# A change to a kernel

A Trainium2 kernel in Tile for eight cores. Each change is traced through the code before it is run; then its result is given, and at the end why.

## The inputs

From the reference program:

~~~python
D_MODEL = 1024
BATCH = 1
SEQ = 512
DEPTH = 1
CHUNK = 64
MIX_WIDTH = D_MODEL
LRU_WIDTH = MIX_WIDTH // 2
ATT_WIDTH = MIX_WIDTH - LRU_WIDTH
LRU_BLOCKS = 8
LRU_BLOCK_W = LRU_WIDTH // LRU_BLOCKS
CONV_W = 4
LRU_C = 8.0
ATT_HEADS = 8
ATT_HEAD_DIM = ATT_WIDTH // ATT_HEADS
Q_BLOCK = 128
D_FF = -(-8 * D_MODEL // (3 * 256)) * 256
IN_COLS = 2 * LRU_WIDTH + 3 * ATT_WIDTH
EPS = 1e-6
CONV_WIDTH = D_MODEL // 2
CONV_GROUPS = 8
CONV_K = 3
ATTN_HEADS = 8
HEAD_DIM = 64
ATTN_WIDTH = ATTN_HEADS * HEAD_DIM
N_BRANCH = 2
FFN_HIDDEN = 2816
FFN_CONV_K = 3
IN_SPLITS = (CONV_WIDTH, CONV_WIDTH, CONV_WIDTH, ATTN_WIDTH, ATTN_WIDTH, ATTN_WIDTH, ATTN_HEADS, N_BRANCH * D_MODEL)
IN_WIDTH = sum(IN_SPLITS)
_drawn_inputs = setup_float32
def setup_float32(seed=0):
    out = dict(first_inputs(seed))
    for name, value in second_inputs(seed + 1).items():
        if name != "x":
            out[name + "_2"] = value
    return out
def setup_float32(seed=0):
    import zlib
    import numpy as np
    out = dict(_drawn_inputs(seed))
    spreads = {}
    factors = {'b_rg': 8.0,
     'b_ig': 8.0,
     'norm_mix_g_2': 2.859,
     'b_gate_2': 8.0,
     'norm_ffn_g_2': 12.461,
     'norm_f_g_2': 7.704}
    for name, (base, spread) in spreads.items():
        noise = np.random.default_rng([zlib.crc32(name.encode()), seed]).standard_normal(out[name].shape)
        drawn = base * np.exp(spread * noise) if base else spread * noise
        out[name] = __import__('jax').numpy.asarray(drawn.astype(out[name].dtype))
    for name, factor in factors.items():
        out[name] = (out[name] * factor).astype(out[name].dtype)
    return out
def setup_inputs():
    return {k: jnp.asarray(v).astype(jnp.bfloat16) for k, v in setup_float32(0).items()}
~~~

## The kernel

This version passes the check below. Parts that the changes do not touch are left out, as marked.

~~~python
import concourse.bass as bass
from concourse import mybir
AF = mybir.ActivationFunctionType
OP = mybir.AluOpType
AX = mybir.AxisListType
BF = mybir.dt.bfloat16
F32 = mybir.dt.float32
GROUPS = [list(range(8))]
EPS = 1e-6
def input_shard_spec():
    return {"x": (None, ("core_a", "core_b", "hbm"), None)}
def kernel(tc, ins, outs):
    nc = tc.nc
    with tc.sbuf_pool(name="sb", bufs=1) as sb, tc.sbuf_pool(name="wk", bufs=2) as wk, \
            tc.psum_pool(name="pp", bufs=7) as pp, tc.psum_pool(name="pw", bufs=1) as pw:
        Kernel(tc, nc, ins, outs[0], sb, wk, pp, pw).run()
class Kernel:
    def __init__(self, tc, nc, ins, out, sb, wk, pp, pw):
        self.tc, self.nc, self.ins, self.out = tc, nc, ins, out
        self.sb, self.wk, self.pp, self.pw = sb, wk, pp, pw
        self.nwarm = 0
    def ps(self, name):
        return self.pp.tile([128, 512], F32, name=name, tag="ps")
    def warm(self, n, rhs=None):
        rhs = self.pt[:] if rhs is None else rhs
        cols = 1
        for d in rhs.shape[1:]:
            cols *= d
        p = self.pw.tile([128, 512], F32, name=f"warm{self.nwarm}", tag="warm")
        self.nwarm += 1
        for _ in range(n):
# ... lines 32 to 38 stand in the diff
        return self.wk.tile(shape, dt, name=name, tag=tag)
    def consts(self):
        nc = self.nc
        g = nc.gpsimd
        self.ident = self.t([128, 128], BF, "ident")
        g.memset(self.ident[:], 0.0)
        g.affine_select(out=self.ident[:], in_=self.ident[:], pattern=[[-1, 128]], compare_op=OP.not_equal,
                        fill=1.0, base=0, channel_multiplier=1)
        self.ones = self.t([128, 128], BF, "ones")
        g.memset(self.ones[:], 1.0 / 1024)
# ... lines 49 to 80 left out
    def loads(self):
        nc, ins = self.nc, self.ins
        S = nc.sync
        self.xin = self.t([64, 1024], BF, "xin")
        S.dma_start(out=self.xin[:], in_=ins["x"][0])
        self.voff = {}
        va = self.t([8, 128], BF, "va")
# ... lines 88 to 133 stand in the diff
            self.tc.add_manual_dep(d.ins, after.ins.name,
                                   mybir.DependencyInfo(mybir.DependencyClass.Sync, mybir.DependencyReason.DATA),
                                   reason="pace")
        return d
    def build_stream(self):
# ... lines 139 to 144 stand in the diff
            def get():
                if name not in W:
                    W[name] = self.t(shape, BF, name, tag=tag or name)
                return W[name]
# ... lines 149 to 172 stand in the diff
        g = tile("w2", [128, 8, 5, 64])
        gv = tile("wvf", [128, 8, 65])
        for i, b in enumerate((0, 3, 1, 4)):
            add(lambda g=g, i=i: g()[:, :, i, :], w[:, :, bass.ds(pid * 64 + b * 512, 64)])
        add(lambda: gv()[:, :, 0:64], w[:, :, bass.ds(pid * 64 + 5 * 512, 64)])
        add(lambda: gv()[:, :, 64:65], w[:, :, bass.ds(pid + 3072, 1)])
        add(lambda g=g: g()[:, :, 4, :], w[:, :, bass.ds(pid * 64 + 2 * 512, 64)])
        g = tile("w2g", [128, 8, 256])
        add(lambda g=g: g()[:, 0:4], w[:, 0:4, bass.ds(pid * 256 + 3080, 256)])
        add(lambda g=g: g()[:, 4:8], w[:, 4:8, bass.ds(pid * 256 + 3080, 256)])
# ... lines 183 to 190 stand in the diff
        nc = self.nc
        p = self.ps("vpa")
        nc.tensor.matmul(p[:, 0:8], self.va[:], self.ident[0:8, 0:8], start=True, stop=True)
        self.vta = self.t([128, 8], F32, "vta")
        nc.vector.tensor_copy(self.vta[:], p[:, 0:8])
    def vec_l(self):
        nc = self.nc
        p = self.ps("vpl")
        for h in range(2):
# ... lines 200 to 224 stand in the diff
        return ap.unsqueeze(2).to_broadcast([128, 8, 64])
    def bc_t(self, ap):
        return ap.unsqueeze(1).to_broadcast([128, 8, 64])
    def small(self, name):
        return self.w([128, 64], F32, name, "small")
    def rsqrt(self, p, out, name):
        nc = self.nc
        n = p.shape[0]
        l = self.small(name + "l")[0:n, 0:p.shape[1]]
        nc.scalar.activation(l, p, AF.Ln, bias=self.epst[0:n, 0:1])
        nc.scalar.activation(out, l, AF.Exp, scale=-0.5)
    def norm(self, x3, g, ones, name):
        nc = self.nc
        sq = [self.w([128, 4, 64], BF, f"{name}sq{i}", f"sq{i}") for i in range(2)]
        nc.scalar.activation(sq[0][:], x3[:, 0:4, :], AF.Square)
        nc.vector.tensor_tensor(sq[1][:], x3[:, 4:8, :], x3[:, 4:8, :], op=OP.mult)
        p = self.ps(name + "ms")
# ... lines 242 to 248 stand in the diff
        hs = []
        for i in range(4):
            h = self.w([128, 2, 64], BF, f"{name}h{i}", f"h{i}")
            nc.vector.tensor_tensor(h[:], xg[:, 2 * i:2 * i + 2, :], r[:].unsqueeze(1).to_broadcast([128, 2, 64]),
                                    op=OP.mult)
            hs.append(h)
        return hs
    def residual(self, xo, xn, po, g, name, scale=None):
        nc = self.nc
        hs, sq = [], []
        for i in range(2):
            h4 = slice(4 * i, 4 * i + 4)
            if scale is None:
                nc.vector.tensor_tensor(xn[:, h4], xo[:, h4], po[i], op=OP.add)
            else:
                nc.vector.scalar_tensor_tensor(xn[:, h4], po[i], scale, xo[:, h4], op0=OP.mult, op1=OP.add)
            for q in (2 * i, 2 * i + 1):
                h = self.w([128, 2, 64], BF, f"{name}h{q}", f"h{q}")
                nc.vector.tensor_tensor(h[:], xn[:, 2 * q:2 * q + 2],
                                        g[:, 2 * q:2 * q + 2].unsqueeze(2).to_broadcast([128, 2, 64]), op=OP.mult)
                hs.append(h)
# ... lines 270 to 280 left out
    def gather(self, hs, name, buf, r=None):
# ... lines 282 to 285 left out
        R = None
        if r is not None:
            R = self.t([128, 8, r.shape[1]], F32, f"{name}R", tag="R")
            pairs.append((R[:], r[:]))
        self.sends(pairs, repeat="R p f -> S p R f")
        return (lambda k: hall[k // kq][:, :, (k % kq) * 64:(k % kq) * 64 + 64]), R
    def sends(self, pairs, **kw):
        outs = [o for o, _ in pairs]
        with self.tc.collective(replica_groups=GROUPS, shared_outs=outs, sems=len(pairs)) as cc:
            incs = [cc.remote_dma_broadcast_einops(o, i, remote_sem=cc.sems[n], **kw) for n, (o, i) in enumerate(pairs)]
            for n, (o, _) in enumerate(pairs):
                cc.wait_inc(cc.sems[n], incs[n], acquire=[o])
# ... lines 298 to 301 left out
    def proj(self, p, hk, lhs, ks, M=128):
        for k in ks:
            mm = self.nc.tensor.matmul(p[0:M, :], lhs(k), hk(k), start=(k == 0), stop=(k == 7))
        return mm
    def tok_proj(self, pv3, hk, w, ks):
        for k in ks:
            for tt in range(4):
                for h in range(2):
                    mm = self.nc.tensor.matmul(pv3[h * 64:h * 64 + 64, tt, :], hk(k)[:, 2 * tt + h, :], w(k),
                                               start=(tt == 0 and k == 0), stop=(tt == 3 and k == 7))
        return mm
    def out_proj(self, w, ks, name):
        p = [self.ps(f"{name}{i}")[:, 0:256].rearrange("p (m t) -> p m t", m=4) for i in range(2)]
        n = len(ks)
        for h in range(2):
            for i, mv in enumerate(ks):
                for m in range(4):
                    mm = self.nc.tensor.matmul(p[h][:, m, :], w(i, 4 * h + m), mv, start=(i == 0 and m == 0),
                                               stop=(i == n - 1 and m == 3))
        return p, mm
# ... lines 322 to 327 left out
    def body(self):
        nc = self.nc
        self.loads()
        self.build_stream()
# ... lines 332 to 338 stand in the diff
        A.activation(jk[0][:], self.xin[:, 0:512], AF.Square, accum_out=s2[:, 0:1])
        V.scalar_tensor_tensor(jk[1][:], self.xin[:, 512:1024], 1.0, self.xin[:, 512:1024], op0=OP.mult, op1=OP.mult,
                               accum_out=s2[:, 1:2])
# ... lines 342 to 352 stand in the diff
            for k in range(4):
                for part in range(2):
                    nc.tensor.matmul(p3[:, k, :], self.xin[:, (4 * hf + k) * 128:(4 * hf + k + 1) * 128], dr[:, part, :],
                                     start=(k == 0 and part == 0), stop=(k == 3 and part == 1))
            for q in range(2):
                h = self.w([128, 2, 64], BF, f"n0h{2 * hf + q}", f"h{2 * hf + q}")
                k0 = 4 * hf + 2 * q
                V.tensor_tensor(h[:], p3[:, 2 * q:2 * q + 2],
# ... lines 361 to 366 stand in the diff
        xT = self.t([128, 8, 64], F32, "xT")
        self.vec_l()
        self.lru_params()
        A.copy(xT[:], px3)
        self.acts("exp_and_others")
        self.warm(5, self.wide(hs))
        y = self.mix1(hk)
# ... lines 374 to 380 stand in the diff
        x1 = self.t([128, 8, 64], F32, "x1")
        hs, sq = self.residual(xT, x1, po, self.v("norm_ffn", 8), "n1")
        p = self.ps("n1ms")
        self.warm(2)
        self.mean(p[:, 0:64], lambda k: self.ones[:], sq)
        r = self.small("n1r")
# ... lines 387 to 398 stand in the diff
        p = self.ps("n4ms")
        self.warm(2)
        self.mean(p[:, 0:64], lambda k: self.ones[:], sq)
        r = self.small("n4r")
# ... lines 403 to 410 stand in the diff
        self.finish(hs, sq)
    def wide(self, hs):
        return hs[0][:].unsqueeze(1).to_broadcast([128, 4, 2, 64])
    def double_norm(self, x2, hs, sq):
        nc = self.nc
        A, V, G = nc.scalar, nc.vector, nc.gpsimd
        p1, p2, p3 = self.ps("n2ms"), self.ps("n3ms"), self.ps("n3mt")
        self.warm(2)
        self.mean(p1[:, 0:64], lambda k: self.ones[:], sq)
        self.mean(p2[:, 0:64], lambda k: self.onesg[:, k, :], sq)
        for k in range(8):
            nc.tensor.matmul(p3[0:64, 0:1], sq[k // 4][:, k % 4, :], self.ones[:, 0:1], start=(k == 0), stop=False)
            nc.tensor.matmul(p3[0:64, 1:2], sq[k // 4][:, k % 4, :], self.onesg[:, k, 0:1], start=False, stop=(k == 7))
# ... lines 424 to 428 left out
        G.memset(rr[64:128, 64:65], 0.0)
        w = ((slice(0, 128), slice(0, 64), p1[:, 0:64], p2[:, 0:64]),
             (slice(0, 64), slice(64, 65), p3[0:64, 0:1], p3[0:64, 1:2]))
        for a, b, m1, m2 in w:
            A.activation(l[a, b], m1, AF.Ln, bias=self.epst[a, 0:1])
        for a, b, m1, m2 in w:
            A.activation(q[a, b], l[a, b], AF.Exp, scale=-1.0)
            V.tensor_tensor(t[a, b], m2, q[a, b], op=OP.mult)
        for a, b, m1, m2 in w:
            A.activation(t[a, b], t[a, b], AF.Ln, bias=self.epst[a, 0:1])
            V.tensor_tensor(t[a, b], t[a, b], l[a, b], op=OP.add)
        for a, b, m1, m2 in w:
            A.activation(rr[a, b], t[a, b], AF.Exp, scale=-0.5)
        A.activation(r1[:], l[:, 0:64], AF.Exp, scale=-0.5)
        hk, R = self.gather(hs, "hall2", 0, rr)
        x3 = self.t([128, 8, 64], F32, "x3", tag="xT")
        G.tensor_tensor(x3[:], x2[:], self.bc_k(self.v("norm_final", 8)), op=OP.mult)
        G.tensor_tensor(x3[:], x3[:], self.bc_t(r1[:]), op=OP.mult)
        return hk, R, x3
    def finish(self, hs, sq):
        nc = self.nc
        ob = self.t([64, 2, 8, 512], BF, "oall", tag="wo")
        oall = [ob[:, i] for i in range(2)]
        osb = [self.t([64, 512], BF, f"osb{i}") for i in range(2)]
        pf = [self.ps(f"pf{i}") for i in range(2)]
        pm = self.ps("n5ms")
        def flip(i):
            for k in range(4):
                nc.tensor.matmul(pf[i][0:64, k * 128:(k + 1) * 128], hs[2 * i + k // 2][:, k % 2, :], self.ident[:],
                                 start=(k == 0), stop=(k == 3))
        flip(0)
        self.mean_t(pm[0:64, 0:1], sq)
        flip(1)
        r = self.t([64, 1], F32, "r5")
        self.rsqrt(pm[0:64, 0:1], r[:], "n5")
        nc.vector.tensor_scalar(osb[0][:], pf[0][0:64, :], r[:, 0:1], None, op0=OP.mult)
        nc.scalar.activation(osb[1][:], pf[1][0:64, :], AF.Copy, scale=r[:, 0:1])
        self.sends([(oall[i], osb[i][:]) for i in range(2)], repeat="R p f -> S p R f")
        for i in range(2):
            nc.sync.dma_start(out=self.out[0].rearrange("(r p) f -> p r f", p=64)[:, :, i * 512:(i + 1) * 512], in_=oall[i])
    def mix1(self, hk):
        nc, ins, wi = self.nc, self.ins, self.wi
        V, A = nc.vector, nc.scalar
        LO, HI = range(4), range(4, 8)
        dg = self.t([64, 4, 2, 64], BF, "dg")
        for i in range(4):
            V.tensor_scalar(dg[:, i], self.ident[0:64, 0:64].unsqueeze(1).to_broadcast([64, 2, 64]),
                            self.vtl[0:64, i:i + 1], None, op0=OP.mult)
# ... lines 477 to 515 stand in the diff
        where = {0: ("z0", 0), 1: ("z1", 0), 2: ("z2", 0), 3: ("z1", 384)}
        zv = {j: Z[n][:, o:o + 512 - 128 * j] for j, (n, o) in where.items()}
        for j, st, sp_ in ((1, True, False), (3, False, True), (2, True, True), (0, True, True)):
# ... lines 519 to 528 stand in the diff
        for n in ("z1", "z2", "z0"):
            o, w = part[n]
            V.tensor_scalar(na[:, o:o + w], Z[n][:, 0:w], 30.0, None, op0=OP.min)
        vS = self.t([128, 4, 64], BF, "vS")
# ... lines 533 to 539 stand in the diff
        V.tensor_tensor(tri[64:128, :], gi, lg, op=OP.mult)
# ... lines 541 to 547 stand in the diff
        V.tensor_copy(vS[:], pv3)
        V.scalar_tensor_tensor(gi, tg, 1.0, lg, op0=OP.add, op1=OP.mult)
        for n in ("z1", "z2", "z0"):
            o, w = part[n]
            V.tensor_tensor(sp[:, o:o + w], Z[n][:, 0:w], na[:, o:o + w], op=OP.max)
            V.tensor_tensor(sp[:, o:o + 128], sp[:, o:o + 128], self.mask01[:], op=OP.mult)
            if n == "z1":
                V.tensor_tensor(sp[:, 384:512], sp[:, 384:512], self.mask01[:], op=OP.mult)
        A.activation(a2[:], a2[:], AF.Ln, bias=self.tiny[0:64, 0:1])
        A.activation(a2[:], a2[:], AF.Exp, scale=0.5)
        spv = {1: sp[:, 0:384], 3: sp[:, 384:512], 2: sp[:, 512:768], 0: sp[:, 768:1280]}
        at = self.t([128, 1280], BF, "at")
        atv = {1: at[:, 0:384], 3: at[:, 384:512], 2: at[:, 512:768], 0: at[:, 768:1280]}
        Sb = {n: self.ps("s" + n) for n in ("z1", "z2", "z0")}
        zv = {j: Sb[n][:, o:o + 512 - 128 * j] for j, (n, o) in where.items()}
        for j, st in ((1, True), (3, False), (2, True), (0, True)):
            nc.tensor.matmul(zv[j], kT[64:128, j * 128:(j + 1) * 128], qT[64:128, j * 128:512], start=st, stop=False)
        def suffix(j, stop):
            n = 512 - 128 * j
            nc.tensor.matmul(zv[j][:, 0:128], self.ident[:], self.kmask[:], start=False, stop=False)
# ... lines 568 to 586 left out
        A.copy(y[64:128, :], pya[64:128, :])
        return y
    def lru_params(self):
# ... lines 590 to 593 left out
        nc.scalar.activation(sv[:, 0:1], sv[:, 1:2], AF.Exp)
        nc.scalar.activation(sv[:, 0:1], sv[:, 0:1], AF.Ln, bias=1.0)
# ... lines 596 to 599 left out
    def ffn(self, hk, R, wname, oname, name, conv, p_in, p_out):
        nc = self.nc
        wi = self.W[wname]
        A, V = nc.scalar, nc.vector
        W = [128, 128, 96]
        G, U = {}, {}
        ras = []
# ... lines 607 to 634 stand in the diff
        p_in = list(p_in)
        for q in range(4):
            mm = self.proj(G[0], hk, lhs(0, 0), range(2 * q, 2 * q + 2), W[0])
            if q == 0:
                self.pump(mm, p_in.pop(0))
            mm = self.proj(U[0], hk, lhs(1, 0), range(2 * q, 2 * q + 2), W[0])
        self.pump(mm, p_in.pop(0))
        for j in (1, 2):
# ... lines 643 to 660 stand in the diff
                finish(j, g, u)
        self.acts("natural_log_exp_and_others")
        po = [self.ps(f"{name}po{h}")[:, 0:256].rearrange("p (m t) -> p m t", m=4) for h in range(2)]
        for j in range(3):
            n, wo = W[j], self.W[f"{oname}{j}"]
            for h in range(2):
                for r in range(8):
                    for m in range(4):
                        mm = nc.tensor.matmul(po[h][:, m, :], wo[0:n, r, (4 * h + m) * 128:(4 * h + m + 1) * 128],
                                              ras[j][0:n, r, :], start=(j == 0 and r == 0 and m == 0),
                                              stop=(j == 2 and r == 7 and m == 3))
                self.pump(mm, (p_out[j] + 1 - h) // 2)
        return po
    def mix2(self, hk, R):
        nc, W, w2 = self.nc, self.W, self.W["w2"]
        V, A, G = nc.vector, nc.scalar, nc.gpsimd
        wvf = W["wvf"]
        s8 = lambda ap: ap.rearrange("p (s t) -> p s t", s=8)
        RT = R[:, :, 0:64]
        rt = self.t([128, 4], F32, "rt")
        pv, pA, pB, pC = self.ps("pv2"), self.ps("p2A"), self.ps("p2B"), self.ps("p2C")
        pv3 = pv[:, 0:260].rearrange("p (t d) -> p t d", t=4)
        lV = lambda k: wvf[:, k, :]
        lA, lB, lC = (lambda k: w2[:, k, 0:2, :]), (lambda k: w2[:, k, 2:4, :]), (lambda k: w2[:, k, 4, :])
        for q in range(4):
# ... lines 686 to 698 stand in the diff
        for h in range(2):
            hs = slice(64 * h, 64 * h + 64)
            V.tensor_copy(rt[hs, :], R[0:64, :, 64].rearrange("p (t h) -> p t h", h=2)[:, :, h])
        V.tensor_tensor(s8(kT[64:128, :]), s8(pB[64:128, :]), RT[64:128], op=OP.mult)
        V.scalar_tensor_tensor(s8(qT[64:128, :]), s8(pA[64:128, :]), 0.125, RT[64:128], op0=OP.mult, op1=OP.mult)
        cbs, ccs = self.t([64, 512], F32, "cbs", tag="hl"), self.t([64, 512], F32, "ccs", tag="a2")
        A.copy(ccs[:], pB[0:64, :])
        A.copy(cbs[:], pA[0:64, :])
        G.tensor_tensor(ccs[:], ccs[:], R2[:], op=OP.mult)
        G.tensor_tensor(s8(cbs[:]), s8(cbs[:]), RT[0:64], op=OP.mult)
# ... lines 709 to 711 left out
        V.tensor_scalar(fs, fs, -1.0, self.nbf[:, 0:1], op0=OP.mult, op1=OP.add)
        V.tensor_scalar(fa, fs, 30.0, None, op0=OP.min)
        A.activation(fa, fa, AF.Exp)
        A.activation(fa, fa, AF.Ln, bias=1.0)
        self.acts("exp_and_others")
        vS = self.t([128, 4, 64], BF, "vS2", tag="vS")
        V.tensor_tensor(vS[:], pv3[:, :, 0:64], rt[:].unsqueeze(2).to_broadcast([128, 4, 64]), op=OP.mult)
        V.tensor_tensor(fm, fs, fa, op=OP.max)
# ... lines 720 to 723 left out
        V.tensor_copy(fb[:, 0], fh[:].unsqueeze(2).to_broadcast([128, 4, 128]))
        V.tensor_copy(fb[:, 1], f4[:, 3, :].unsqueeze(2).to_broadcast([128, 4, 128]))
        P, S = {}, {}
        for i in (3, 2, 1, 0):
            n = 128 * (i + 1)
            s = self.ps(f"s2{i}")
            nc.tensor.matmul(s[:, 0:n], qT[64:128, i * 128:(i + 1) * 128], kT[64:128, 0:n], start=True, stop=False)
            nc.tensor.matmul(s[:, i * 128:n], self.ident[:], self.cmask[:], start=False, stop=False)
            for hl in range(2):
                for jj in range(i + 1):
# ... lines 734 to 750 stand in the diff
            V.reciprocal(st[:, 2:3], st[:, 1:2])
            V.tensor_scalar(pe[:, 0:n], pe[:, 0:n], st[:, 2:3], None, op0=OP.mult)
# ... lines 753 to 761 left out
        weights(0, *s0)
        pu = self.ps("p2u")
# ... lines 764 to 789 stand in the diff
        for j in (3, 2, 1, 0):
            n = 512 - 128 * j
            nc.tensor.matmul(pya[64:128, j * 128:(j + 1) * 128], vS[:, j, :], pts[j][:, 0:128], start=(j == 3), stop=False)
            if j < 3:
                nc.tensor.matmul(pya[64:128, (j + 1) * 128:512], vS[:, j, :], pts[j][:, 128:n], start=False, stop=(j == 0))
# ... lines 795 to 807 stand in the diff
            ps = [self.ps(f"pca{h}{b}")[:, 0:256].rearrange("p (m t) -> p m t", m=4) for b in range(2)]
# ... lines 809 to 823 stand in the diff
~~~

## The check

Each version is built for the chip and then run in the instruction-level simulator with its race detector on. The run must end, and the outputs must be finite and agree with the reference within bounds. A version can fail by a data race, a semaphore race, a deadlock, NaN or inf, wrong values, a read of memory that it has not written, or a refusal by the build. The simulator fills memory that was never written with NaN and refuses most reads of bytes that still belong to an earlier tile. Tile gives a tile its slot at its first write; tiles of one tag take their slots in the order in which the code first writes them, while other ready work may be reordered; a deadlock over slots is found when the kernel is built.

## Change 1, to the kernel above

~~~diff
--- before.py
+++ after.py
@@ -32,7 +32,10 @@
             self.nc.tensor.matmul(p[:, 0:cols], self.ident[:], rhs, start=True, stop=True)
     def pump(self, mm, n):
         for _ in range(n):
-            self.stream.pop(0)(mm)
+            c = self.stream.pop(0)
+            c(mm)
+            while self.stream and getattr(self.stream[0], "small", False):
+                self.stream.pop(0)(mm)
     def t(self, shape, dt, name, **kw):
         return self.sb.tile(shape, dt, name=name, **kw)
     def w(self, shape, dt, name, tag):
@@ -88,46 +91,32 @@
         S.dma_start(out=va[:], in_=ins["norm_mix"][0].rearrange("(k p) -> k p", p=128))
         self.pid = pid = nc.sync.partition_id()
         self.va = va
-        vr = self.t([128, 128], BF, "vrows")
-        nc.vector.memset(vr[:], 0.0)
-        vl = self.t([8, 64], BF, "vl")
-        row = 0
-        def put(name, n, parts):
-            nonlocal row
-            self.voff[name] = row
-            for c0, cn, src in parts:
-                S.dma_start(out=vr[row:row + n, c0:c0 + cn], in_=src)
-            row += n
+        self.wi = self.t([128, 8, 5, 64], BF, "wi")
+        wsrc = ins["w_in"][0].rearrange("(k p) (b n) -> p k b n", p=128, b=5)
+        for i, b in enumerate((0, 2, 1, 3, 4)):
+            S.dma_start(out=self.wi[:, :, i, :], in_=wsrc[:, :, b, bass.ds(pid * 64, 64)])
+        vl = self.vl = self.t([8, 64], BF, "vl")
         S.dma_start(out=vl[0:4, :], in_=ins["conv_w"][0][:, bass.ds(pid * 64, 64)])
         S.dma_start(out=vl[4:5, :], in_=ins["conv_b"][:, bass.ds(pid * 64, 64)])
         S.dma_start(out=vl[5:6, :], in_=ins["b_rg"][0][bass.ds(pid, 1), :])
         S.dma_start(out=vl[6:7, :], in_=ins["b_ig"][0][bass.ds(pid, 1), :])
         S.dma_start(out=vl[7:8, :], in_=ins["lru_lambda"][:, bass.ds(pid * 64, 64)])
-        self.vl = vl
-        self.wi = self.t([128, 8, 5, 64], BF, "wi")
-        wsrc = ins["w_in"][0].rearrange("(k p) (b n) -> p k b n", p=128, b=5)
-        for i, b in enumerate((0, 2, 1, 3, 4)):
-            S.dma_start(out=self.wi[:, :, i, :], in_=wsrc[:, :, b, bass.ds(pid * 64, 64)])
         self.wg = self.t([64, 2, 64], BF, "wg")
         S.dma_start(out=self.wg[:, 0, :], in_=ins["w_rg"][0][bass.ds(pid, 1)].rearrange("a c d -> c (a d)"))
         S.dma_start(out=self.wg[:, 1, :], in_=ins["w_ig"][0][bass.ds(pid, 1)].rearrange("a c d -> c (a d)"))
-        put("gy", 8, [(0, 64, ins["norm_lru_out"][0].rearrange("(k p) -> k p", p=64)),
-                      (64, 64, ins["norm_att_out"][0].rearrange("(k p) -> k p", p=64))])
-        for nm, ap in (("norm_ffn", ins["norm_ffn"][0]), ("norm_final", ins["norm_final"]),
-                       ("norm_mix_g_2", ins["norm_mix_g_2"][0]),
-                       ("norm_ffn_g_2", ins["norm_ffn_g_2"][0]), ("norm_f_g_2", ins["norm_f_g_2"])):
-            put(nm, 8, [(0, 128, ap.rearrange("(k p) -> k p", p=128))])
-        put("b_gate", 2, [(0, 128, ins["b_gate_2"][0].rearrange("(b c) -> b c", c=128)[bass.ds(pid * 2, 2), :])])
-        put("cmw", 3, [(0, 64, ins["conv_mix_w_2"][0][:, bass.ds(pid * 64, 64)])])
-        cfw = ins["conv_ffn_w_2"][0].rearrange("k (b c) -> k b c", b=2)
-        for j in range(3):
-            n = 128 if j < 2 else 96
-            for b in range(2):
-                put(f"cfw{b}{j}", 3, [(0, n, cfw[:, b, bass.ds(pid * 352 + j * 128, n)])])
-        assert row <= 128
+    def vec_loads(self):
+        ins, G = self.ins, self.nc.gpsimd
+        self.vr1, self.vr2 = self.t([16, 128], BF, "vr1"), self.t([37, 128], BF, "vr2")
+        self.cf = self.t([6, 352], BF, "cf")
         self.bf_bc = self.t([128, 1], BF, "bf_bc")
-        S.dma_start(out=self.bf_bc[:], in_=ins["b_f_2"][:, bass.ds(pid, 1)].to_broadcast([128, 1]))
-        self.vr = vr
+        G.dma_start(out=self.vr1[0:8, 0:64], in_=ins["norm_lru_out"][0].rearrange("(k p) -> k p", p=64))
+        G.dma_start(out=self.vr1[0:8, 64:128], in_=ins["norm_att_out"][0].rearrange("(k p) -> k p", p=64))
+        G.dma_start(out=self.vr1[8:16, :], in_=ins["norm_ffn"][0].rearrange("(k p) -> k p", p=128))
+        self.voff = {"gy": (1, 0), "norm_ffn": (1, 8), "b_gate": (2, 32), "cmw": (2, 34)}
+        for i, (nm, ap) in enumerate((("norm_final", ins["norm_final"]), ("norm_mix_g_2", ins["norm_mix_g_2"][0]),
+                                      ("norm_ffn_g_2", ins["norm_ffn_g_2"][0]), ("norm_f_g_2", ins["norm_f_g_2"]))):
+            self.voff[nm] = (2, 8 * i)
+            G.dma_start(out=self.vr2[8 * i:8 * i + 8, :], in_=ap.rearrange("(k p) -> k p", p=128))
     def dma(self, out, in_, after=None):
         d = self.nc.sync.dma_start(out=out, in_=in_)
         if after is not None:
@@ -139,6 +128,12 @@
         ins, pid = self.ins, self.pid
         st = self.stream = []
         add = lambda o, i: st.append(lambda mm: self.dma(o(), i, mm))
+        self.nvec = 0
+        def vec(o, i):
+            def go(mm):
+                self.dma(o(), i, mm)
+            go.small = True
+            st.append(go)
         W = {}
         self.W = W
         def tile(name, shape, tag=None):
@@ -149,24 +144,29 @@
             return get
         def pair(name, w0, w1, tag=None):
             g = tile(name, [128, 8, 1024], tag)
-            for s in range(0, 8, 4):
+            for s in range(0, 8, 2):
                 for h, w in enumerate((w0, w1)):
-                    add(lambda g=g, h=h, s=s: g()[h * 64:h * 64 + 64, s:s + 4, :],
-                        w.rearrange("(s p) d -> p s d", p=64)[:, s:s + 4, :])
+                    add(lambda g=g, h=h, s=s: g()[h * 64:h * 64 + 64, s:s + 2, :],
+                        w.rearrange("(s p) d -> p s d", p=64)[:, s:s + 2, :])
         def ffn_in(name, w):
             g = tile(name, [128, 8, 2, 352], "wfi")
             src = w.rearrange("(k p) (b n) -> p k b n", p=128, b=2)
-            for k in range(0, 8, 4):
+            for k in range(0, 8, 2):
                 for b in range(2):
-                    add(lambda g=g, k=k, b=b: g()[:, k:k + 4, b, :], src[:, k:k + 4, b, bass.ds(pid * 352, 352)])
+                    add(lambda g=g, k=k, b=b: g()[:, k:k + 2, b, :], src[:, k:k + 2, b, bass.ds(pid * 352, 352)])
         def ffn_out(name, w):
             src = w.rearrange("(s r) d -> r s d", s=8)
             for j in range(3):
                 n = 128 if j < 2 else 96
                 g = tile(f"{name}{j}", [128, 8, 1024], f"wfo{j}")
-                for s in range(0, 8, 2):
-                    add(lambda g=g, n=n, s=s: g()[0:n, s:s + 2, :], src[j * 128:j * 128 + n, s:s + 2, :])
+                for s in range(8):
+                    add(lambda g=g, n=n, s=s: g()[0:n, s:s + 1, :], src[j * 128:j * 128 + n, s:s + 1, :])
         pair("wo", ins["w_out"][0][0:512], ins["w_out"][0][512:1024])
+        vec(lambda: self.vr2[32:34, :],
+            ins["b_gate_2"][0].rearrange("(b c) -> b c", c=128)[bass.ds(pid * 2, 2), :])
+        vec(lambda: self.vr2[34:37, 0:64], ins["conv_mix_w_2"][0][:, bass.ds(pid * 64, 64)])
+        vec(lambda: self.cf[:], ins["conv_ffn_w_2"][0].rearrange("k (b n) -> (k b) n", b=2)[:, bass.ds(pid * 352, 352)])
+        vec(lambda: self.bf_bc[:], ins["b_f_2"][:, bass.ds(pid, 1)].to_broadcast([128, 1]))
         ffn_in("wfi", ins["w_ffn_in"][0])
         ffn_out("wfo", ins["w_ffn_out"][0])
         w = ins["w_in_2"][0].rearrange("(k p) n -> p k n", p=128)
@@ -183,8 +183,8 @@
         pair("wca", ins["w_out_conv_2"][0], ins["w_out_attn_2"][0])
         g = tile("wo2", [128, 8, 1024], "wo")
         src = ins["w_o_2"][0].rearrange("(s p) d -> p s d", p=128)
-        for q in range(0, 8, 2):
-            add(lambda g=g, q=q: g()[:, q:q + 2, :], src[:, q:q + 2, :])
+        for q in range(8):
+            add(lambda g=g, q=q: g()[:, q:q + 1, :], src[:, q:q + 1, :])
         ffn_in("wup", ins["w_up_2"][0])
         ffn_out("wd", ins["w_down_2"][0])
     def vec_a(self):
@@ -200,25 +200,37 @@
             nc.tensor.matmul(p[64 * h:64 * h + 64, 0:8], self.vl[:], self.ident[0:8, 0:8], start=True, stop=True)
         self.vtl = self.t([128, 8], F32, "vtl")
         nc.vector.tensor_copy(self.vtl[:], p[:, 0:8])
-    def vec_b(self):
-        nc = self.nc
-        p = self.ps("vps")
-        nc.tensor.matmul(p[:, 0:128], self.vr[:], self.ident[:], start=True, stop=True)
-        self.vt = self.t([128, 128], F32, "vt")
-        nc.vector.tensor_copy(self.vt[:], p[:, 0:128])
+    def vec_b1(self):
+        nc = self.nc
+        p = self.ps("vps1")
+        nc.tensor.matmul(p[:, 0:16], self.vr1[:], self.ident[0:16, 0:16], start=True, stop=True)
+        self.vt1 = self.t([128, 16], F32, "vt1")
+        nc.vector.tensor_copy(self.vt1[:], p[:, 0:16])
+    def vec_b2(self):
+        nc, G = self.nc, self.nc.gpsimd
+        p = self.ps("vps2")
+        nc.tensor.matmul(p[:, 0:37], self.vr2[:], self.ident[0:37, 0:37], start=True, stop=False)
+        for j in range(3):
+            n = 128 if j < 2 else 96
+            nc.tensor.matmul(p[0:n, 40 + 6 * j:46 + 6 * j], self.cf[:, j * 128:j * 128 + n], self.ident[0:6, 0:6],
+                             start=False, stop=(j == 2))
+        self.vt2 = self.t([128, 58], F32, "vt2")
+        nc.vector.tensor_copy(self.vt2[:, 0:37], p[:, 0:37])
+        nc.vector.tensor_copy(self.vt2[:, 40:52], p[:, 40:52])
+        nc.vector.tensor_copy(self.vt2[0:96, 52:58], p[0:96, 52:58])
         g1 = self.v("norm_final", 8)
         self.g12 = self.t([128, 8], F32, "g12")
-        nc.gpsimd.tensor_tensor(self.g12[:], g1, self.v("norm_mix_g_2", 8), op=OP.mult)
+        G.tensor_tensor(self.g12[:], g1, self.v("norm_mix_g_2", 8), op=OP.mult)
         gs = self.t([128, 8], F32, "gs")
-        nc.gpsimd.tensor_tensor(gs[:], g1, g1, op=OP.mult)
+        G.tensor_tensor(gs[:], g1, g1, op=OP.mult)
         self.onesg = self.t([128, 8, 128], BF, "onesg")
-        nc.gpsimd.tensor_tensor(self.onesg[:], self.ones[:].unsqueeze(1).to_broadcast([128, 8, 128]),
-                                gs[:].unsqueeze(2).to_broadcast([128, 8, 128]), op=OP.mult)
-        nc.gpsimd.tensor_scalar(self.nbf[:], self.bf_bc[:], -1.0, None, op0=OP.mult)
-        nc.gpsimd.tensor_scalar(self.hbg[:], self.v("b_gate", 2), 0.5, None, op0=OP.mult)
+        G.tensor_tensor(self.onesg[:], self.ones[:].unsqueeze(1).to_broadcast([128, 8, 128]),
+                        gs[:].unsqueeze(2).to_broadcast([128, 8, 128]), op=OP.mult)
+        G.tensor_scalar(self.nbf[:], self.bf_bc[:], -1.0, None, op0=OP.mult)
+        G.tensor_scalar(self.hbg[:], self.v("b_gate", 2), 0.5, None, op0=OP.mult)
     def v(self, name, n=1, k=0, rows=128):
-        o = self.voff[name] + k
-        return self.vt[0:rows, o:o + n]
+        i, o = self.voff[name]
+        return (self.vt1 if i == 1 else self.vt2)[0:rows, o + k:o + k + n]
     def acts(self, name):
         self.nc.scalar.preload_act_table_set(name)
     def bc_k(self, ap):
@@ -242,7 +254,7 @@
         for k in range(8):
             mm = nc.tensor.matmul(p[:, 0:64], ones[:], sq[k // 4][:, k % 4, :], start=(k == 0), stop=(k == 7))
         self.last_ms = mm
-        xg = self.w([128, 8, 64], F32, name + "xg", "xg")
+        xg = self.t([128, 8, 64], F32, name + "xg", tag="x2")
         nc.vector.tensor_tensor(xg[:], x3, self.bc_k(g), op=OP.mult)
         r = self.small(name + "r")
         self.rsqrt(p[:, 0:64], r[:], name)
@@ -332,7 +344,7 @@
         W = self.W
         self.nbf, self.hbg = self.t([128, 1], F32, "nbf"), self.t([128, 2], F32, "hbg")
         self.acts("natural_log_exp_and_others")
-        self.warm(2)
+        self.warm(16, self.ident[:])
         V, A = nc.vector, nc.scalar
         s2 = self.t([64, 4], F32, "s2")
         jk = [self.t([64, 512], BF, f"jk{i}", tag=f"osb{i}") for i in range(2)]
@@ -342,11 +354,11 @@
         V.tensor_scalar(s2[:, 1:2], s2[:, 1:2], 1.0 / 1024, EPS, op0=OP.mult, op1=OP.add)
         A.activation(s2[:, 2:3], s2[:, 0:1], AF.Ln, scale=1.0 / 1024, bias=s2[:, 1:2])
         A.activation(s2[:, 3:4], s2[:, 2:3], AF.Exp, scale=-0.5)
-        self.vec_a()
         i64 = self.ident[0:64, 0:64]
         dr = self.t([64, 2, 64], BF, "dr")
         V.tensor_scalar(dr[:, 0, :], i64, s2[:, 3:4], None, op0=OP.mult)
         V.scalar_tensor_tensor(dr[:, 1, :], i64, s2[:, 3:4], dr[:, 0, :], op0=OP.mult, op1=OP.subtract)
+        self.vec_a()
         hs = []
         for hf in range(2):
             p3 = self.ps(f"pn{hf}")[:, 0:256].rearrange("p (k t) -> p k t", k=4)
@@ -361,6 +373,7 @@
                                 self.vta[:, k0:k0 + 2].unsqueeze(2).to_broadcast([128, 2, 64]), op=OP.mult)
                 hs.append(h)
         hk, _ = self.gather(hs, "hall0", 0)
+        self.vec_loads()
         px3 = self.ps("px")[:].rearrange("p (k t) -> p k t", k=8)
         for k in range(8):
             nc.tensor.matmul(px3[:, k, :], self.xin[:, k * 128:(k + 1) * 128], i64, start=(k == 0), stop=(k == 7))
@@ -374,7 +387,7 @@
         yr = self.a2a(y, "yr", "ra0")
         self.warm(6)
         ys = self.norm(yr[:], self.v("gy", 8), self.onesb, "ny")
-        self.pump(self.last_ms, 2)
+        self.pump(self.last_ms, 3)
         self.warm(4)
         po, mm = self.out_proj(lambda i, m: W["wo"][:, i, m * 128:(m + 1) * 128],
                                [ys[i // 2][:, i % 2, :] for i in range(8)], "po1")
@@ -387,12 +400,12 @@
         self.rsqrt(p[:, 0:64], r[:], "n1")
         self.acts("silu_and_others")
         hk, R = self.gather(hs, "hall1", 1, r)
-        self.warm(6, self.wide(hs))
-        po = self.ffn(hk, R, "wfi", "wfo", "f1", None, [3, 2, 1, 1, 1, 1], [3, 4, 0])
+        self.vec_b2()
+        self.warm(2, self.wide(hs))
+        po = self.ffn(hk, R, "wfi", "wfo", "f1", None, [4, 3, 3, 3, 2, 2], [7, 2, 0])
         x2 = self.t([128, 8, 64], F32, "x2", tag="x2")
         hs, sq = self.residual(x1, x2, po, self.g12, "n2")
         hk, R, x3 = self.double_norm(x2, hs, sq)
-        self.warm(6, self.wide(hs))
         x4 = self.t([128, 8, 64], F32, "x4", tag="a")
         po = self.mix2(hk, R)
         hs, sq = self.residual(x3, x4, po, self.v("norm_ffn_g_2", 8), "n4", 0.5)
@@ -403,8 +416,8 @@
         self.rsqrt(p[:, 0:64], r[:], "n4")
         self.acts("silu_and_others")
         hk, R = self.gather(hs, "hall3", 1, r)
-        self.warm(6, self.wide(hs))
-        po = self.ffn(hk, R, "wup", "wd", "f2", "cfw", [1, 1, 1, 1, 0, 0], [0, 0, 0])
+        self.warm(2, self.wide(hs))
+        po = self.ffn(hk, R, "wup", "wd", "f2", "cfw", [4, 3, 3, 2, 0, 0], [0, 0, 0])
         assert not self.stream, len(self.stream)
         x5 = self.t([128, 8, 64], F32, "x5", tag="tri")
         hs, sq = self.residual(x4, x5, po, self.v("norm_f_g_2", 8), "n5")
@@ -477,39 +490,43 @@
         hb = self.t([128, 1], F32, "hb")
         V.tensor_scalar(hb[0:64, :], self.vtl[0:64, 5:6], 0.5, None, op0=OP.mult)
         V.tensor_scalar(hb[64:128, :], self.vtl[64:128, 6:7], 0.5, None, op0=OP.mult)
-        pA, pB, pv = self.ps("pA"), self.ps("pB"), self.ps("pv")
+        self.vec_b1()
+        pX, pQ, pK, pv, pxc, pG = (self.ps(n) for n in ("pX", "pQ", "pK", "pv", "pxc", "pG"))
         pv3 = pv[:, 0:256].rearrange("p (t d) -> p t d", t=4)
-        lA, lB = (lambda k: wi[:, k, 0:2, :]), (lambda k: wi[:, k, 2:4, :])
         lV = lambda k: wi[:, k, 4, :]
+        def part(ps, b, ks):
+            for k in ks:
+                for o, p in enumerate(ps):
+                    mm = nc.tensor.matmul(p[64 * o:64 * o + 64, :], wi[:, k, b + o, :], hk(k), start=(k == 0),
+                                          stop=(k == 7))
+            return mm
         for q in range(3):
-            mm = self.proj(pA, hk, lA, range(2 * q, 2 * q + 2))
+            mm = part((pX, pQ), 0, range(2 * q, 2 * q + 2))
+            if q == 0:
+                self.pump(mm, 6)
             if q == 2:
-                self.proj(pA, hk, lA, range(6, 8))
-            self.proj(pB, hk, lB, range(2 * q, 2 * q + 2))
-            if q == 0:
-                self.pump(mm, 3)
+                part((pX, pQ), 0, range(6, 8))
+            part((pG, pK), 2, range(2 * q, 2 * q + 2))
         xp = self.t([64, 515], BF, "xp")
         V.memset(xp[:, 0:3], 0.0)
-        A.copy(xp[:, 3:515], pA[0:64, :])
+        A.copy(xp[:, 3:515], pX[0:64, :])
         qT, kT = self.t([128, 512], BF, "qT"), self.t([128, 512], BF, "kT")
-        V.tensor_scalar(qT[64:128, :], pA[64:128, :], 0.125, None, op0=OP.mult)
-        mm = self.proj(pB, hk, lB, range(6, 8))
-        self.pump(mm, 2)
-        V.tensor_copy(kT[64:128, :], pB[64:128, :])
+        V.tensor_scalar(qT[64:128, :], pQ[64:128, :], 0.125, None, op0=OP.mult)
+        mm = part((pG, pK), 2, range(6, 8))
+        self.pump(mm, 4)
+        V.tensor_copy(kT[64:128, :], pK[64:128, :])
         F = lambda nm: self.t([64, 512], F32, nm)
         ti, a, a2, hl = (F(n) for n in ("ti", "a", "a2", "hl"))
         tri, thg, g2 = (self.t([128, 512], F32, n) for n in ("tri", "thg", "g2"))
         tr = tri[0:64, :]
-        lg = pB[0:64, :]
+        lg = pG[0:64, :]
         P = nc.gpsimd
         gi = g2[64:128, :]
         A.activation(gi, lg, AF.Square)
         P.tensor_scalar(gi, gi, 0.044715, 1.0, op0=OP.mult, op1=OP.add)
-        pxc = self.ps("pxc")
         for i in range(4):
             mm = nc.tensor.matmul(pxc[:], dg[:, i].rearrange("p a c -> p (a c)"), xp[:, i:i + 512], start=(i == 0),
                                   stop=(i == 3))
-        self.pump(mm, 2)
         xc = self.t([128, 512], BF, "xc")
         V.tensor_scalar(xc[:], pxc[:], self.vtl[:, 4:5], None, op0=OP.add)
         Z = {n: self.ps(n) for n in ("z0", "z1", "z2")}
@@ -519,10 +536,8 @@
             nc.tensor.matmul(zv[j], kT[64:128, j * 128:(j + 1) * 128], qT[64:128, j * 128:512], start=st, stop=sp_)
         pri = self.ps("pri")
         mm = nc.tensor.matmul(pri[:], self.wg[:].rearrange("p a d -> p (a d)"), xc[0:64, :], start=True, stop=True)
-        self.pump(mm, 2)
+        self.pump(mm, 4)
         mm = self.tok_proj(pv3, hk, lV, range(8))
-        self.pump(mm, 2)
-        self.vec_b()
         na = self.t([128, 1280], F32, "na")
         sp = self.t([128, 1280], BF, "sp")
         part = {"z1": (0, 512), "z2": (512, 256), "z0": (768, 512)}
@@ -533,7 +548,7 @@
         sv = self.sv
         ns = sv[:, 2:3]
         A.activation(tri[:], pri[:], AF.Tanh, scale=0.5, bias=hb[:, 0:1])
-        A.activation(na[:, 0:768], na[:, 0:768], AF.Exp)
+        self.pump(A.activation(na[:, 0:768], na[:, 0:768], AF.Exp), 4)
         A.activation(na[:, 768:1280], na[:, 768:1280], AF.Exp)
         A.activation(a[:], tr, AF.Exp, scale=ns, bias=ns)
         V.scalar_tensor_tensor(ti[:], tri[64:128, :], 1.0, xc[64:128, :], op0=OP.add, op1=OP.mult)
@@ -541,7 +556,7 @@
         A.activation(thg[:], tri[:], AF.Tanh, scale=self.tsc[:, 0:1], bias=self.tsc[:, 1:2])
         th, tg = thg[0:64, :], thg[64:128, :]
         self.acts("natural_log_exp_and_others")
-        A.activation(na[:, 0:768], na[:, 0:768], AF.Ln, bias=1.0)
+        self.pump(A.activation(na[:, 0:768], na[:, 0:768], AF.Ln, bias=1.0), 2)
         A.activation(na[:, 768:1280], na[:, 768:1280], AF.Ln, bias=1.0)
         V.tensor_tensor(a2[:], a[:], a[:], op=OP.mult)
         V.scalar_tensor_tensor(a2[:], a2[:], 1.0, th, op0=OP.add, op1=OP.mult)
@@ -607,28 +622,29 @@
         def lhs(b, j):
             return lambda k: wi[:, k, b, j * 128:j * 128 + W[j]]
         r3 = R[:]
-        def scaled(p, n, name, eng):
-            u = self.w([128, 512], F32, name, "pr")
-            if eng is nc.gpsimd:
-                A.copy(u[0:n, :], p[0:n, :])
-                p = u
-            eng.tensor_tensor(u[0:n, :].rearrange("p (s t) -> p s t", s=8), p[0:n, :].rearrange("p (s t) -> p s t", s=8),
-                              r3[0:n], op=OP.mult)
+        def scaled(p, n, name, tag):
+            u = self.w([128, 512], F32, name, tag)
+            V.tensor_tensor(u[0:n, :].rearrange("p (s t) -> p s t", s=8), p[0:n, :].rearrange("p (s t) -> p s t", s=8),
+                            r3[0:n], op=OP.mult)
             return u
-        def conv_of(p, b, j, eng):
+        def conv_a(b, j):
             n = W[j]
-            u = scaled(p, n, f"{name}p{b}{j}", eng)
+            u = scaled((G, U)[b][j], n, f"{name}p{b}{j}", f"pr{b}")
             t = self.w([128, 512], F32, f"{name}t{b}{j}", f"cv{b}")
-            c = lambda i: self.v(f"{conv}{b}{j}", 1, i, n)
-            A.activation(t[0:n, :], u[0:n, :], AF.Copy, scale=c(2))
-            V.scalar_tensor_tensor(t[0:n, 1:512], u[0:n, 0:511], c(1), t[0:n, 1:512], op0=OP.mult, op1=OP.add)
-            V.scalar_tensor_tensor(t[0:n, 2:512], u[0:n, 0:510], c(0), t[0:n, 2:512], op0=OP.mult, op1=OP.add)
+            A.activation(t[0:n, :], u[0:n, :], AF.Copy, scale=self.vt2[0:n, 44 + 6 * j + b:45 + 6 * j + b])
+            return u, t
+        def conv_b(b, j, ut):
+            n, (u, t) = W[j], ut
+            for i in (1, 0):
+                c = 40 + 6 * j + 2 * i + b
+                V.scalar_tensor_tensor(t[0:n, 2 - i:512], u[0:n, 0:510 + i], self.vt2[0:n, c:c + 1], t[0:n, 2 - i:512],
+                                       op0=OP.mult, op1=OP.add)
             return t
         def finish(j, g, u):
             n = W[j]
             act = self.w([128, 512], BF, f"{name}a{j}", "act")
             A.activation(g[0:n, :], g[0:n, :], AF.Silu)
-            V.tensor_tensor(act[0:n, :], g[0:n, :], u[0:n, :], op=OP.mult)
+            (nc.gpsimd if conv and j < 2 else V).tensor_tensor(act[0:n, :], g[0:n, :], u[0:n, :], op=OP.mult)
             ras.append(self.a2a(act, f"{name}ra{j}", f"ra{j}", n))
         for j in range(3):
             G[j], U[j] = self.ps(f"{name}g{j}"), self.ps(f"{name}u{j}")
@@ -643,18 +659,17 @@
             self.pump(self.proj(G[j], hk, lhs(0, j), range(8), W[j]), p_in.pop(0))
             self.pump(self.proj(U[j], hk, lhs(1, j), range(8), W[j]), p_in.pop(0))
         if conv:
-            eng = {(0, j): nc.gpsimd if j < 2 else V for j in range(3)}
-            eng.update({(1, j): nc.gpsimd if j < 2 else V for j in range(3)})
-            c = {}
-            for j in range(3):
-                c[0, j] = conv_of(G[j], 0, j, eng[0, j])
-                if j > 0:
-                    finish(j - 1, c[0, j - 1], c[1, j - 1])
-                c[1, j] = conv_of(U[j], 1, j, eng[1, j])
-            finish(2, c[0, 2], c[1, 2])
+            order = [(0, 0), (1, 0), (0, 1), (1, 1), (0, 2), (1, 2)]
+            c, d = {order[0]: conv_a(*order[0])}, {}
+            for i, bj in enumerate(order):
+                if i < 5:
+                    c[order[i + 1]] = conv_a(*order[i + 1])
+                d[bj] = conv_b(*bj, c[bj])
+                if bj[0] == 1:
+                    finish(bj[1], d[0, bj[1]], d[bj])
         else:
             for j in range(3):
-                g = scaled(G[j], W[j], f"{name}p{j}", V)
+                g = scaled(G[j], W[j], f"{name}p{j}", "pr0")
                 u = self.w([128, 512], F32, f"{name}u{j}", "cv0")
                 V.tensor_tensor(u[0:W[j], :].rearrange("p (s t) -> p s t", s=8),
                                 U[j][0:W[j], :].rearrange("p (s t) -> p s t", s=8), r3[0:W[j]], op=OP.mult)
@@ -686,13 +701,13 @@
             ks = range(2 * q, 2 * q + 2)
             mm = self.proj(pA, hk, lA, ks)
             if q == 0:
-                self.pump(mm, 2)
+                self.pump(mm, 4)
             mm = self.proj(pB, hk, lB, ks)
-        self.pump(mm, 2)
+        self.pump(mm, 6)
         mm = self.tok_proj(pv3, hk, lV, range(8))
-        self.pump(mm, 2)
+        self.pump(mm, 4)
         mm = self.proj(pC, hk, lC, range(8), 64)
-        self.pump(mm, 2)
+        self.pump(mm, 4)
         qT, kT = self.t([128, 512], BF, "qT2", tag="qT"), self.t([128, 512], BF, "kT2", tag="kT")
         R2 = self.t([64, 512], F32, "R2", tag="ti")
         G.tensor_tensor(s8(R2[:]), RT[0:64], RT[0:64], op=OP.mult)
@@ -734,17 +749,18 @@
                     mm = nc.tensor.matmul(s[:, jj * 128:n], fb[:, hl, jj, :], self.pt[:, 0:n - jj * 128], start=False,
                                           stop=(jj == i and hl == 1))
             S[i] = s
-        self.pump(mm, 2)
+        self.pump(mm, 5)
         prod = self.t([64, 514], BF, "prod")
         V.memset(prod[:, 0:2], 0.0)
         dg = self.t([64, 3, 64], BF, "dg2")
         for i in range(3):
             V.tensor_scalar(dg[:, i, :], self.ident[0:64, 0:64], self.v("cmw", 1, i, 64), None, op0=OP.mult)
+        pe4 = self.t([128, 4, 512], BF, "pe4", tag="wi")
         def softmax(i):
             n, s = 128 * (i + 1), S[i]
             st = self.t([128, 4], F32, f"st{i}")
             V.reduce_max(st[:, 0:1], s[:, 0:n], axis=AX.X, negate=True)
-            pe = self.t([128, 512], BF, f"pe{i}", tag=["qTx", "g2x", "vv", "vw"][i])
+            pe = pe4[:, i]
             A.activation(pe[:, 0:n], s[:, 0:n], AF.Exp, bias=st[:, 0:1], accum_out=st[:, 1:2])
             return n, st, pe
         def weights(i, n, st, pe):
@@ -764,26 +780,27 @@
         for i in range(3):
             nc.tensor.matmul(pu[0:64, :], dg[:, i, :], prod[:, i:i + 512], start=(i == 0), stop=(i == 2))
         y = self.t([128, 512], BF, "y2", tag="y1")
-        gb = self.t([128, 8, 2, 64], BF, "gb", tag="sp")
+        gb = [self.t([128, 512], BF, f"gb{b}", tag=("sp", "at")[b]) for b in range(2)]
         def gate_mm(b):
             pg = self.ps(f"p2g{b}")
-            self.pump(self.proj(pg, hk, lambda k: W["w2g"][:, k, b * 128:(b + 1) * 128], range(8)), 2)
+            self.pump(self.proj(pg, hk, lambda k: W["w2g"][:, k, b * 128:(b + 1) * 128], range(8)), 3 - b)
             return pg
         def gate_act(b, pg):
-            ge = self.w([128, 512], F32, f"ge{b}", "pr")
+            ge = self.w([128, 512], F32, f"ge{b}", f"pr{b}")
             V.tensor_tensor(s8(ge[:]), s8(pg[:]), RT, op=OP.mult)
             A.activation(ge[:], ge[:], AF.Tanh, scale=0.5, bias=self.hbg[:, b:b + 1])
-            V.tensor_scalar(gb[:, :, b, :], s8(ge[:]), 1.0, None, op0=OP.add)
+            V.tensor_scalar(gb[b][:], ge[:], 1.0, None, op0=OP.add)
         pg0 = gate_mm(0)
         pya = self.ps("pya2")
         pts = {}
+        pt4 = self.t([128, 4, 512], BF, "pt4", tag="na")
         for j in (3, 2, 1, 0):
             pt = self.ps(f"pt{j}")
             n = 512 - 128 * j
             for i in range(3, j - 1, -1):
                 nc.tensor.matmul(pt[:, (i - j) * 128:(i - j + 1) * 128], P[i][:, j * 128:(j + 1) * 128], self.ident[:],
                                  start=(i == 3), stop=(i == j))
-            ptS = self.t([128, 512], BF, f"ptS{j}", tag=["pts0", "pts1", "xc", "xp"][j])
+            ptS = pt4[:, j]
             (A.copy if j % 2 == 0 else V.tensor_copy)(ptS[:, 0:n], pt[:, 0:n])
             pts[j] = ptS
         V.tensor_tensor(y[0:64, :], cbs[:], pu[0:64, :], op=OP.mult)
@@ -795,13 +812,11 @@
         A.copy(y[64:128, :], pya[64:128, :])
         yr = self.a2a(y, "yr2", "ra0")
         pg1 = gate_mm(1)
-        gate_act(0, pg0)
-        gate_act(1, pg1)
-        gr = self.t([128, 8, 2, 64], BF, "gr", tag="at")
-        self.sends([(gr[:].rearrange("p r b t -> p r (b t)"), gb[:].rearrange("p s b t -> p s (b t)"))],
-                   rearrange="R p S f -> S p R f")
+        gr = [self.t([128, 8, 64], BF, f"gr{b}", tag=f"gr{b}") for b in range(2)]
+        for b, pg in ((0, pg0), (1, pg1)):
+            gate_act(b, pg)
+            self.sends([(gr[b][:], gb[b][:].rearrange("p (s t) -> p s t", s=8))], rearrange="R p S f -> S p R f")
         self.acts("natural_log_exp_and_others")
-        g8 = gr[:].rearrange("p r b t -> p (r b) t")
         mx, m2 = self.t([128, 8, 64], F32, "mx", tag="tri"), self.t([128, 8, 64], F32, "m2", tag="g2")
         mb = [self.t([128, 4, 64], BF, f"mb{i}") for i in range(2)]
         for h in range(2):
@@ -809,15 +824,15 @@
             for r in range(8):
                 for m in range(4):
                     for b in range(2):
-                        o = 64 * b
-                        mm = nc.tensor.matmul(ps[b][:, m, :], W["wca"][o:o + 64, r, (4 * h + m) * 128:(4 * h + m + 1) * 128],
+                        o, c = 64 * b, (2 * m + h) * 128
+                        mm = nc.tensor.matmul(ps[b][:, m, :], W["wca"][o:o + 64, r, c:c + 128],
                                               yr[o:o + 64, r, :], start=(r == 0 and m == 0), stop=(r == 7 and m == 3))
-            self.pump(mm, 2)
+            self.pump(mm, 3)
             c = slice(4 * h, 4 * h + 4)
-            V.tensor_tensor(mx[:, c], ps[0], g8[:, 4 * h:4 * h + 4], op=OP.mult)
-            V.tensor_tensor(m2[:, c], ps[1], g8[:, 8 + 4 * h:12 + 4 * h], op=OP.mult)
+            V.tensor_tensor(mx[:, c], ps[0], gr[h][:, 0:4], op=OP.mult)
+            V.tensor_tensor(m2[:, c], ps[1], gr[h][:, 4:8], op=OP.mult)
             V.tensor_tensor(mb[h][:], mx[:, c], m2[:, c], op=OP.add)
-        po, mm = self.out_proj(lambda i, m: W["wo2"][:, i, m * 128:(m + 1) * 128],
+        po, mm = self.out_proj(lambda i, m: W["wo2"][:, 2 * (i % 4) + i // 4, m * 128:(m + 1) * 128],
                                [mb[i // 4][:, i % 4, :] for i in range(8)], "po2")
         self.pump(mm, 2)
         return po
~~~

### Trace

1. Diff inventory, in order.
- `pump` also pops entries marked `small` after each counted one.
- `loads` drops `vr` and its memset. `wi` loads earlier, and the new `vec_loads` issues GpSimd DMAs into `vr1` [16,128] and `vr2` [37,128] and makes `cf` and `bf_bc`.
- `build_stream` adds `vec` entries, halves most chunk sizes, and queues four small DMAs after `wo`.
- `vec_b` splits into `vec_b1` and `vec_b2`, with `vt1` and `vt2`; `v` takes (tile, offset).
- `norm`: `xg` moves to tag `x2`.
- Body: warm counts, `vec_a` later, `vec_loads` after the first gather, `vec_b2` after `hall1`, new pump lists.
- `mix1`: separate banks `pX`, `pQ`, `pK`, `pG`; pumps tied to activations.
- `ffn`: `conv_a`/`conv_b`, tags `pr0`/`pr1`, GpSimd product for two conv tiles.
- `mix2`: `pe4` on tag `wi`, `pt4` on `na`, gates split into `gb[b]`/`gr[b]`, column blocks permuted in `wca` and row chunks in `wo2`.

2. Does the stream end empty at `assert not self.stream`? Counted entries: `wo` 8, `wfi` 8, `wfo` 24, `w2`/`wvf` 7, `w2g` 2, `wca` 8, `wo2` 8, `wup` 8, `wd` 24, which is 97. Pumps: `mix1` 6+4+4+4+2 = 20; `last_ms` 3 (23); first ffn 4+3+3+3+2+2 = 17 (40); `p_out` [7,2,0] gives 4+3, 1+1, 0+0 = 9 (49); `mix2` 4+6+4+4 = 18 (67), 5 (72), gates 3+2 (77), 3+3 (83), 2 (85); second ffn 4+3+3+2 = 12 (97). The totals agree, so the assert holds on the printed pumps.

3. Are the small DMAs issued before `vec_b2` reads them? The eighth counted entry falls in `mix1`'s second pump (6+4). After it, `getattr(self.stream[0], "small", False)` drains all four. `vec_b2` is called later, after `hall1`, so `vr2`, `cf` and `bf_bc` have their writers earlier in the code and Tile orders the reads after them.

4. Are all bytes of the new vector tiles written? `vr1`: rows 0–7 take columns 0:64 and 64:128, rows 8–15 take all 128. It is full. `cf` is [6,352], and its source `"k (b n) -> (k b) n"` sliced to 352 columns fills six full rows.
`vr2`: `self.vr2[8 * i:8 * i + 8, :]` for i = 0..3 fills rows 0–31, and `self.vr2[32:34, :]` fills rows 32–33. The last writer is `vec(lambda: self.vr2[34:37, 0:64], ...)`, so rows 34, 35 and 36 get only columns 0–63. Their columns 64–127 need another writer.

5. Who else writes `vr2[34:37, 64:128]`? The old code had `nc.vector.memset(vr[:], 0.0)` on the whole row tile; the diff removes it. `vec_loads` is printed in full and contains DMAs only. The omitted parts are unchanged code, and the name `vr2` did not exist before this change, so none can fill it. The tile has its own name and no shared tag in `sb` (bufs=1). Nothing writes these 3 × 64 elements.

6. Are those bytes read? `nc.tensor.matmul(p[:, 0:37], self.vr2[:], self.ident[0:37, 0:37], start=True, stop=False)` takes the whole [37,128] tile as the stationary operand. The Trainium skill's page on the tensor engine states a matmul is `lhsT.T @ rhs`, so output partition m sums `vr2[k, m] * ident[k, n]` over k = 0..36. For m = 64, k = 34 the factor is unwritten. The identity zero does not screen it: NaN times 0 is NaN. All 37 columns on partitions 64–127 would be spoiled, not just the `cmw` columns, although `self.v("cmw", 1, i, 64)` later uses only rows 0–63. `vt2[:, 0:37]` then carries `norm_final`, `norm_ffn_g_2` and the rest. The read is unconditional on every core.

7. Could the build stop first? PSUM tag `ps` has 7 slots. In `mix1`, first writes run `vps1`, `pX`, `pQ`, `pG`, `pK`, `pxc`, Z, `pri`, `pv`. When `pv` is written, the needed banks are `pG`, three Z, `pri` and `pv`, six; `pX`, `pQ`, `pK` and `pxc` have readers earlier in the code (`xp`, `qT`, `kT`, `xc`). The `S*` tiles need only the seventh slot and those freed by `pri` and by `pv` or `pG`, whose readers come earlier in the code and need nothing from them. No cycle appears.

8. Is the second group in `vec_b2` sound? It writes columns 40–57 of the same bank with start=False, after a start over all 128 partitions. On the skill's PSUM page, the first matmul clears the bits of the bank across the written quadrants, so these columns overwrite. The copies read `52:58` only on 0:96, so no unwritten PSUM is read.

9. Conv order: `cv0` has two slots. The third tile is made at i=3, after `finish(0, ...)` at i=1, the last user of the first. Coefficient columns 40+6j+2i+b match rows (k b). The GpSimd product uses SBUF tiles only.

10. Gate permutation: rank r, block b holds column r·256+b·128, thus branch r//4, chunk 2(r%4)+b. `gr[h][:, 0:4]` meets `c = (2 * m + h) * 128`, and `wo2` uses `2 * (i % 4) + i // 4`. These are consistent. `pe4` needs 4096 bytes per partition in `wi`'s 5120; `pt4` needs 4096 in `na`'s 5120.

11. Weighing: the only fault found is certain on every schedule. The first place it is met is the transpose of `vr2` in `vec_b2`, reading columns 64–127 of rows 34–36 that nothing wrote. NaN downstream would be its consequence. The forecast is a failure by reading unwritten memory.

Verdict before the run: it reads memory that it has not written, or goes out of bounds (chance of passing: 4 in 100).

### Result

The version read memory that it had not written, or went out of bounds.

~~~text
concourse.bass_interp.WorkerFailure: Worker process crashed during simulation: 1 (exit code 1), 2 (exit code 1), 3 (exit code 1), 4 (exit code 1), 5 (exit code 1), 6 (exit code 1), 7 (exit code 1), 8 (exit code 1)
Worker 1 raised RuntimeError: Attempt to read data for sbuf tensor vr2_243 (id: 39) accessed memory that's partially uninitialized
(The other workers' errors are in this exception's `raised`, and on stderr.)
~~~

## Why change 1 failed

Another version passed the same check. Against the failing version:

~~~diff
--- before.py
+++ after.py
@@ -107,6 +107,7 @@
     def vec_loads(self):
         ins, G = self.ins, self.nc.gpsimd
         self.vr1, self.vr2 = self.t([16, 128], BF, "vr1"), self.t([37, 128], BF, "vr2")
+        G.memset(self.vr2[:], 0.0)
         self.cf = self.t([6, 352], BF, "cf")
         self.bf_bc = self.t([128, 1], BF, "bf_bc")
         G.dma_start(out=self.vr1[0:8, 0:64], in_=ins["norm_lru_out"][0].rearrange("(k p) -> k p", p=64))
@@ -210,10 +211,10 @@
         nc, G = self.nc, self.nc.gpsimd
         p = self.ps("vps2")
         nc.tensor.matmul(p[:, 0:37], self.vr2[:], self.ident[0:37, 0:37], start=True, stop=False)
-        for j in range(3):
+        for j in (2, 0, 1):
             n = 128 if j < 2 else 96
             nc.tensor.matmul(p[0:n, 40 + 6 * j:46 + 6 * j], self.cf[:, j * 128:j * 128 + n], self.ident[0:6, 0:6],
-                             start=False, stop=(j == 2))
+                             start=False, stop=(j == 1))
         self.vt2 = self.t([128, 58], F32, "vt2")
         nc.vector.tensor_copy(self.vt2[:, 0:37], p[:, 0:37])
         nc.vector.tensor_copy(self.vt2[:, 40:52], p[:, 40:52])
~~~

The tile is made by `self.t([37, 128], BF, "vr2")`. Its writers fill rows 0–31 with four eight-row DMAs and rows 32–33 with `self.vr2[32:34, :]`. Rows 34–36 are filled only through `self.vr2[34:37, 0:64]`, so 3 × 64 = 192 elements, in columns 64–127, have no writer.

The change removed the row tile `vr` together with `nc.vector.memset(vr[:], 0.0)`, which had covered such gaps. In `vec_b2` the matmul reads all of `self.vr2[:]`. The message names `vr2_243` and calls it "partially uninitialized". It does not name the instruction, but the left-out lines are unchanged and the name `vr2` is new, so this matmul is the tile's only reader. The rule comes from the message and the stated check: a matmul like this one that reads unwritten bytes is refused.

The added `G.memset(self.vr2[:], 0.0)` writes those bytes before the DMAs overwrite the rest. This is a cure for the reported fault: every element that the matmul reads is then written. The passing version also reorders the `cf` matmuls, so that the one with `stop=True` covers 128 output partitions and not 96. That edit touches no byte of `vr2`, and the message says nothing of it.

On a chip the harm depends on the leftover bytes (not run). A finite leftover times an identity zero adds nothing, and `self.v("cmw", 1, i, 64)` uses only partitions 0–63. A NaN or infinite leftover in column m would spoil all 37 columns on partition m, one of partitions 64–127.

The trace in hindsight. The forecast was right. Steps 4 to 6 decided it: rows 34–36 get 64 of 128 columns, the removed memset has no successor, and the matmul takes the whole tile. Recounted, the missing part is 192 elements, and the pumps sum to 97 against 97 counted entries. Step 5 reached past left-out lines, but on the sound ground that they are unchanged and the name `vr2` is new; the message bears it out. Step 7 judged the slots with the tail of `mix1` unprinted. Since the simulator ran, the build found no slot deadlock. The run stopped at `vr2`, so beyond what the build checks, such as slots, it settles nothing about steps 8 to 10, which concern what comes after that read. Step 8 in particular stays open: the passing version changed the order of the matmuls that it judged, and no run shown has the memset without that reorder.

To carry over. When one zeroed staging tile is split into smaller tiles and its memset goes, add up the DMA rectangles of each new tile against the full slice that the matmul reads. Do not count on an identity's zeros to hide unwritten elements.
